# A change to a kernel

A Trainium2 kernel in Tile for eight cores. Each change is traced through the code before it is run; then its result is given, and at the end why.

## The inputs

From the reference program:

~~~python
D_MODEL = 1024
BATCH = 1
SEQ = 2048
DEPTH = 1
CHUNK = 64
GM_BLOCK = 128
GM_HEADS = 4
GM_HEAD_DIM = 128
GM_DIM = GM_HEADS * GM_HEAD_DIM
HG_HEADS = 4
HG_DK = 128
HG_DV = 128
HG_FDIM = HG_HEADS * HG_DK
HG_IDIM = HG_HEADS * HG_DV
N_BRANCH = 2
D_FF = 2816
CONV_W = 3
EPS = 1e-6
TINY = 1e-30
LB_MAX = 0.999
IN_SIZES = (GM_DIM, GM_DIM, HG_FDIM, HG_FDIM, HG_IDIM, HG_IDIM, N_BRANCH * D_MODEL)
IN_COLS = 2 * GM_DIM + 2 * HG_FDIM + 2 * HG_IDIM + N_BRANCH * D_MODEL
kernel_name = "hybrid_gmlp_hgrn2_convffn_trunk"
_drawn_inputs = setup_float32
def setup_float32(seed: int = 0) -> dict:
    key = jax.random.key(0)
    ks = jax.random.split(key, 20)
    f32 = jnp.float32
    def nrm(k, shape, scale):
        return jax.random.normal(k, shape, f32) * scale
    return {
        "x": nrm(ks[0], (BATCH, SEQ, D_MODEL), 1.0),
        "mix_norm": 1.0 + nrm(ks[1], (DEPTH, D_MODEL), 0.05),
        "w_in": nrm(ks[2], (DEPTH, D_MODEL, IN_COLS), D_MODEL ** -0.5),
        "gm_ln_g": 1.0 + nrm(ks[3], (DEPTH, GM_DIM), 0.05),
        "gm_ln_b": nrm(ks[4], (DEPTH, GM_DIM), 0.02),
        "gm_ws": nrm(ks[5], (DEPTH, GM_HEADS, GM_BLOCK, GM_BLOCK), GM_BLOCK ** -0.5),
        "gm_bs": 1.0 + nrm(ks[6], (DEPTH, GM_HEADS, GM_BLOCK), 0.1),
        "hg_lb_logits": nrm(ks[7], (DEPTH, HG_FDIM), 0.5),
        "hg_norm_g": 1.0 + nrm(ks[8], (DEPTH, HG_DV), 0.05),
        "w_br_gm": nrm(ks[9], (DEPTH, GM_DIM, D_MODEL), GM_DIM ** -0.5),
        "w_br_hg": nrm(ks[10], (DEPTH, HG_IDIM, D_MODEL), HG_IDIM ** -0.5),
        "w_out": nrm(ks[11], (DEPTH, D_MODEL, D_MODEL), D_MODEL ** -0.5),
        "ffn_norm": 1.0 + nrm(ks[12], (DEPTH, D_MODEL), 0.05),
        "w_up": nrm(ks[13], (DEPTH, D_MODEL, 2 * D_FF), D_MODEL ** -0.5),
        "conv_w": nrm(ks[14], (DEPTH, CONV_W, 2 * D_FF), CONV_W ** -0.5),
        "conv_b": nrm(ks[15], (DEPTH, 2 * D_FF), 0.02),
        "w_down": nrm(ks[16], (DEPTH, D_FF, D_MODEL), D_FF ** -0.5),
        "final_norm": 1.0 + nrm(ks[17], (D_MODEL,), 0.05),
    }
def setup_float32(seed=0):
    import zlib
    import numpy as np
    out = dict(_drawn_inputs(seed))
    spreads = {}
    factors = {'gm_ln_g': 4.112,
     'gm_ln_b': 8.0,
     'hg_norm_g': 3.474,
     'conv_b': 4.232,
     'gm_bs': 2.955,
     'ffn_norm': 2.711}
    for name, (base, spread) in spreads.items():
        noise = np.random.default_rng([zlib.crc32(name.encode()), seed]).standard_normal(out[name].shape)
        drawn = base * np.exp(spread * noise) if base else spread * noise
        out[name] = __import__('jax').numpy.asarray(drawn.astype(out[name].dtype))
    for name, factor in factors.items():
        out[name] = (out[name] * factor).astype(out[name].dtype)
    return out
def setup_inputs():
    return {k: jnp.asarray(v).astype(jnp.bfloat16) for k, v in setup_float32(0).items()}
~~~

## The kernel

This version passes the check below. Lines that stand in the diff are not repeated here, as marked.

~~~python
import numpy as np
from concourse import mybir, bass
from concourse.masks import make_identity
from concourse.libnrt import PhysicalAddress, get_dma_mask_from_physical, logical_to_physical_core_id
from concourse.kernels.custom_comms.operand import DstId, remote_transfer
AF = mybir.ActivationFunctionType
OP = mybir.AluOpType
F32 = mybir.dt.float32
BF = mybir.dt.bfloat16
D = 1024
TOK = 256
NH = 4
DFF = 2816
EPS = 1e-6
TINY = 1e-30
ALL = [list(range(8))]
def input_shard_spec():
    return {"x": (None, ("core_a", "core_b", "hbm"), None)}
def _rank_table():
    t = np.zeros((8, 128, 24), np.float32)
    for p in range(8):
        for r in range(8):
            t[p, :, r] = 1.0 if r < p else 0.0
            t[p, :, 8 + r] = 0.0 if r < p else 1.0
            t[p, :, 16 + r] = 1.0 if r == p - 1 else 0.0
    return t.reshape(8, 128 * 24)
def _level_masks():
    m = np.zeros((128, 6, 32), np.int32)
    for p in range(128):
        j = p % 32
        for i in range(32):
            m[p, 0, i] = 1 if i == j else 0
            for li, h in enumerate((1, 2, 4, 8, 16)):
                ok = (j // (2 * h) == i // (2 * h)) and (j // h) % 2 == 0 and (i // h) % 2 == 1
                m[p, 1 + li, i] = 1 if ok else 0
    return m
def kernel(tc, ins, outs):
    nc = tc.nc
    PE, V, S, G = nc.tensor, nc.vector, nc.scalar, nc.gpsimd
    out = outs[0]
    x_d = ins["x"]
    w_in = ins["w_in"][0].rearrange("(k p) c -> p k c", p=128)
    w_up = ins["w_up"][0].rearrange("(k p) c -> p k c", p=128)
    w_down = ins["w_down"][0].rearrange("(k p) c -> p k c", p=128)
    w_gm = ins["w_br_gm"][0].rearrange("(k p) c -> p k c", p=128)
# ... lines 46 to 60 stand in the diff
            return t
        def wgrp(w, c0, n=512):
            return wtile(w[:, :, c0:c0 + n])
        xs = sp.tile([128, 2, D], BF, name="xs")
        nc.sync.dma_start(out=xs[:, 0, :], in_=x_d[0, 0:128, :])
# ... lines 66 to 78 stand in the diff
        pid = nc.sync.partition_id()
# ... lines 80 to 85 stand in the diff
        nc.sync.dma_start(out=bs[:], in_=ins["gm_bs"][0].rearrange("(o h) i -> o (h i)", o=1))
        warm = cp.tile([128, 512], BF, name="warm")
        V.memset(warm[:], 0.0)
        ident = cp.tile([128, 128], BF, name="ident")
        make_identity(nc, ident[:])
        ones_r = cp.tile([1, 128], BF, name="ones_r")
        V.memset(ones_r[:], 1.0)
        mhalf = cp.tile([128, 8], F32, name="mhalf")
# ... lines 94 to 161 stand in the diff
            V.tensor_scalar(fg[:, hp, :], fg[:, hp, :], TINY, None, OP.max)
            for h in (2 * pr, 2 * pr + 1):
# ... lines 164 to 234 stand in the diff
                            t0 = b * 128 + s * 32
                            PE.matmul(p[s * 32:(s + 1) * 32, h * 2 + b, :], lhsT=M[:, h, t0:t0 + 32], rhs=M[:, h, t0 + 32:t0 + 64],
# ... lines 237 to 261 stand in the diff
        PE.transpose(pc[:, 184:185], stg[0:1, 6, :], ident[0:1, 0:1])
        V.tensor_copy(cst[:], pc[:, 0:185])
        g2f = cst[:, 176:184]
        gnf = cst[:, 184:185]
# ... lines 266 to 388 stand in the diff
        V.tensor_reduce(hred[:], hsel[:].rearrange("p r c -> p c r"), mybir.AxisListType.X, OP.add)
        V.tensor_copy(h2T[:, :, 0:2], hred[:].rearrange("p (k t) -> p k t", t=2))
        ccx.close()
        es1.close()
        p2 = es.enter_context(tc.tile_pool(name="ffn", bufs=1, reuse_waits="tile"))
        t2p = es.enter_context(tc.tile_pool(name="ffntmp", bufs=4, reuse_waits="tile"))
        actT = p2.tile([128, 22, TOK], BF, name="actT")
        wdt = [p2.tile([128, 4 if i < 5 else 2, D], BF, name=f"wd{i}") for i in range(6)]
# ... lines 397 to 460 stand in the diff
                root = PhysicalAddress.from_phys(logical_to_physical_core_id(base, arm.node_id_4, trn_type="TRN2"))
                def mask_from(r):
                    return get_dma_mask_from_physical(
                        logical_to_physical_core_id(base + r, arm.node_id_4, trn_type="TRN2"), root.phys)
                total = sum(bin(mask_from(r)).count("1") for r in range(8))
                for i, (b, hf) in enumerate(pieces):
                    sl = slice(hf * 512, (hf + 1) * 512)
                    c2.remote_dma_fused([remote_transfer(
                        dst_ids=[DstId(rid=root.rid, pnc=root.pnc)], dma_engine_mask=mask_from(rank),
# ... lines 470 to 477 stand in the diff
~~~

## The check

Each version is built for the chip and then run in the instruction-level simulator with its race detector on. The run must end, and the outputs must be finite and agree with the reference within bounds. A version can fail by a data race, a semaphore race, a deadlock, NaN or inf, wrong values, a read of memory that it has not written, or a refusal by the build. The simulator fills memory that was never written with NaN and refuses most reads of bytes that still belong to an earlier tile. Tile gives a tile its slot at its first write; tiles of one tag take their slots in the order in which the code first writes them, while other ready work may be reordered; a deadlock over slots is found when the kernel is built. The race detector takes semaphore waits and drains, with what follows from them, as order. Queue order serves between TensorE's matmuls and transposes, except in the row-tile case below; on another engine it does not order a compute instruction's write after an earlier compute instruction's read, whatever the distance. It also counts as data races, when nothing orders them, two engines on one PSUM bank and 32-partition quadrant, reads included; two matmuls from different row tiles of one tiling mode into one bank and quadrant; and two Pool instructions in which different Q7 cores both read or both write the same 16 partitions, the cores being counted from each operand's start partition. A wait on an engine's compute instruction covers its earlier compute instructions. Most reads of SBUF or PSUM bytes last written under another tensor's name are refused, padding included.

## Change 1, to the kernel above

~~~diff
--- before.py
+++ after.py
@@ -46,15 +46,24 @@
     w_hg = ins["w_br_hg"][0].rearrange("(k p) c -> p k c", p=128)
     w_o = ins["w_out"][0].rearrange("(k p) c -> p k c", p=128)
     from contextlib import ExitStack
+    ET = mybir.EngineType
     with ExitStack() as es:
         cp = es.enter_context(tc.tile_pool(name="const", bufs=1))
         pp = es.enter_context(tc.tile_pool(name="persist", bufs=1))
         sm_ = es.enter_context(tc.tile_pool(name="small", bufs=8))
         wp = es.enter_context(tc.tile_pool(name="wts", bufs=8))
-        ps = es.enter_context(tc.tile_pool(name="psum", bufs=4, space=bass.MemoryType.PSUM))
+        ps = es.enter_context(tc.tile_pool(name="psum", bufs=2, space=bass.MemoryType.PSUM))
         es1 = ExitStack()
         sp = es1.enter_context(tc.tile_pool(name="act", bufs=1))
         tp = es1.enter_context(tc.tile_pool(name="tmp", bufs=2))
+        ms = ExitStack()
+        ms.enter_context(tc.manual_schedule(engines={ET.PE, ET.Activation, ET.DVE, ET.Pool, ET.SP}))
+        side = [0]
+        def pa4(shape, dt, name):
+            return ps.tile(shape, dt, name=name, tag="a", bufs=4)
+        def pbc(shape, dt, name):
+            side[0] ^= 1
+            return ps.tile(shape, dt, name=name, tag="bc"[side[0]])
         def wtile(src):
             t = wp.tile([128, src.shape[1], src.shape[2]], BF, name="w", tag="w")
             nc.sync.dma_start(out=t[:], in_=src)
@@ -66,13 +75,18 @@
         stg = cp.tile([44, 7, 128], BF, name="stg")
         S.dma_start(out=stg[0:8, 4, :], in_=ins["mix_norm"][0].rearrange("(k p) -> k p", p=128))
         nc.sync.dma_start(out=xs[:, 1, :], in_=x_d[0, 128:256, :])
-        wf = wgrp(w_in, 1536)
+        wfh = []
+        for i in range(2):
+            t = sp.tile([128, 8, 256], BF, name=f"wf{i}")
+            nc.sync.dma_start(out=t[:], in_=w_in[:, :, 1536 + 256 * i:1792 + 256 * i])
+            wfh.append(t)
         nc.sync.dma_start(out=stg[:, 0:3, :], in_=ins["conv_w"][0].rearrange("t (c p) -> c t p", p=128))
         nc.sync.dma_start(out=stg[:, 3, :], in_=ins["conv_b"][0].rearrange("(c p) -> c p", p=128))
         nc.sync.dma_start(out=stg[0:8, 5, :], in_=ins["ffn_norm"][0].rearrange("(k p) -> k p", p=128))
         nc.sync.dma_start(out=stg[0:1, 6, :], in_=ins["hg_norm_g"][:, :])
+        wq = wgrp(w_in, 1024)
         wi = wgrp(w_in, 2048)
-        wq = wgrp(w_in, 1024)
+        wgt = [wgrp(w_in, 3072)]
         mk = cp.tile([128, 6, 32], mybir.dt.int32, name="mk")
         mtab = nc.inline_tensor(_level_masks(), name="level_masks")
         nc.sync.dma_start(out=mk[:], in_=mtab[:, :, :])
@@ -80,6 +94,7 @@
         rt = cp.tile([128, 24], F32, name="rt")
         rtab = nc.inline_tensor(_rank_table(), name="rank_table")
         nc.sync.dma_start(out=rt[:], in_=rtab[bass.ds(pid, 1), :].rearrange("o (p c) -> (o p) c", p=128))
+        wgt.append(wgrp(w_in, 3584))
         wsn = cp.tile([128, 4, 128], BF, name="wsn")
         nc.sync.dma_start(out=wsn[:], in_=ins["gm_ws"][0].rearrange("h i j -> i h j"))
         bs = cp.tile([1, 512], BF, name="bs")
@@ -94,68 +109,85 @@
         V.memset(mhalf[:], -0.5)
         zer = cp.tile([128, TOK], F32, name="zer")
         V.memset(zer[:], 0.0)
-        pwm = ps.tile([128, 512], F32, name="pwm", tag="b")
-        for i in range(10):
+        bs256 = sp.tile([128, NH, TOK], F32, name="bs256", tag="C4")
+        V.memset(bs256[:, :, TOK - 1:TOK], 1.0)
+        AS = sp.tile([128, 8, 32], BF, name="AS")
+        V.memset(AS[:], 0.0)
+        pwm = pa4([128, 512], F32, "pwm")
+        for i in range(9):
             PE.matmul(pwm[:], lhsT=warm[:, 0:128], rhs=warm[:], start=True, stop=True)
         g1f = cp.tile([128, 8], F32, name="g1f")
-        pg = ps.tile([128, 8], BF, name="pg", tag="b")
+        pg = pa4([128, 8], BF, "pg")
         PE.transpose(pg[:], stg[0:8, 4, :], ident[0:8, 0:8])
-        V.tensor_copy(g1f[:], pg[:])
         st_all = sp.tile([128, 8, 520], BF, name="st_all", tag="big1")
         hal_all = sp.tile([128, 8, 16], BF, name="hal_all")
         ccx = ExitStack()
         cc = ccx.enter_context(tc.collective(replica_groups=ALL, shared_outs=[st_all[:], hal_all[:]], sems=2))
-        def rstd(ss, n, scale):
-            V.tensor_scalar(ss, ss, scale, EPS, OP.mult, OP.add)
+        def rpow(ss, n):
             rr = sm_.tile([128, n], F32, name="rr", tag="rr", bufs=8)
             G.tensor_tensor(rr[:], ss, mhalf[:, 0:n], OP.pow)
             return rr
-        def to_T(src, dst, b, g, eng):
+        def stat(name):
+            return sm_.tile([128, 1], F32, name=name, tag="ss", bufs=16)
+        def transp(src, pts):
             for half in range(2):
-                pt = ps.tile([128, 4, 128], BF, name="pt", tag="b")
                 for kk in range(4):
                     kt = half * 4 + kk
-                    PE.transpose(pt[:, kk, :], src[:, kt * 128:(kt + 1) * 128], ident[:])
-                if eng[half] is V:
-                    V.tensor_tensor(dst[:, half * 4:half * 4 + 4, :], pt[:],
-                                    g[:, half * 4:half * 4 + 4].unsqueeze(2).broadcast_to([128, 4, 128]), OP.mult)
-                else:
-                    for kk in range(4):
-                        kt = half * 4 + kk
-                        S.activation(dst[:, kt, :], pt[:, kk, :], AF.Copy, scale=g[:, kt:kt + 1])
+                    PE.transpose(pts[half][:, kk, :], src[:, kt * 128:(kt + 1) * 128], ident[:])
+        def evac_T(pts, dst, g):
+            V.tensor_tensor(dst[:, 0:4, :], pts[0][:], g[:, 0:4].unsqueeze(2).broadcast_to([128, 4, 128]), OP.mult)
+            for kk in range(4):
+                S.activation(dst[:, 4 + kk, :], pts[1][:, kk, :], AF.Copy, scale=g[:, 4 + kk:5 + kk])
         hT = sp.tile([128, 8, TOK], BF, name="hT", tag="B4")
         xn = sp.tile([128, 2, D], BF, name="xn", tag="A4")
+        sts = []
         for b in range(2):
-            junk = tp.tile([128, D], BF, name="junk", tag="junk", bufs=2)
-            ss = sm_.tile([128, 1], F32, name="ss", tag="ss", bufs=8)
+            sA, sB, t = stat("sA"), stat("sB"), stat("t")
+            junk = tp.tile([128, 512], BF, name="junk", tag="junk", bufs=4)
+            S.activation(junk[:], xs[:, b, 0:512], AF.Square, accum_out=sA[:])
+            junk = tp.tile([128, 512], BF, name="junk", tag="junk", bufs=4)
+            V.scalar_tensor_tensor(junk[:], xs[:, b, 512:D], 1.0, xs[:, b, 512:D], OP.mult, OP.mult, accum_out=sB[:])
+            V.tensor_scalar(sB[:], sB[:], 1.0 / D, EPS, OP.mult, OP.add)
+            V.tensor_scalar(t[:], sA[:], 1.0 / D, sB[:], OP.mult, OP.add)
+            sts.append(rpow(t[:], 1))
             if b == 0:
-                S.activation(junk[:], xs[:, b, :], AF.Square, accum_out=ss[:])
-            else:
-                V.scalar_tensor_tensor(junk[:], xs[:, b, :], 1.0, xs[:, b, :], OP.mult, OP.mult, accum_out=ss[:])
-            rr = rstd(ss[:], 1, 1.0 / D)
-            V.tensor_scalar(xn[:, b, :], xs[:, b, :], rr[:], None, OP.mult)
-            to_T(xn[:, b, :], hT[:, :, b * 128:(b + 1) * 128], b, g1f, (V, S))
-        def mmT(dst, w, c, rhs, nk=8, k0=0):
+                V.tensor_copy(g1f[:], pg[:])
+        Bp = sp.tile([128, NH, TOK], F32, name="Bp")
+        G.memset(Bp[:], 1.0)
+        AT = sp.tile([128, NH, 2, 128], BF, name="AT")
+        G.memset(AT[:], 0.0)
+        for b in range(2):
+            for hf in range(2):
+                V.tensor_scalar(xn[:, b, hf * 512:(hf + 1) * 512], xs[:, b, hf * 512:(hf + 1) * 512], sts[b][:], None, OP.mult)
+            pts = [pbc([128, 4, 128], BF, "pt") for _ in range(2)]
+            transp(xn[:, b, :], pts)
+            evac_T(pts, hT[:, :, b * 128:(b + 1) * 128], g1f)
+        def mmT(dst, w, c, rhs, nk=8):
             for kt in range(nk):
                 PE.matmul(dst, lhsT=w[:, kt, c * 128:(c + 1) * 128], rhs=rhs(kt), start=kt == 0, stop=kt == nk - 1)
-        def pair_T(w, rhs=lambda kt: hT[:, kt, :]):
-            for pr in range(2):
-                p = ps.tile([128, 2, TOK], F32, name="pp", tag="a")
-                for c in range(2):
-                    mmT(p[:, c, :], w, pr * 2 + c, rhs)
-                yield pr, p
-        def nat(w):
-            for b in range(2):
-                p = ps.tile([128, 512], F32, name="pn", tag="a")
-                for kt in range(8):
-                    PE.matmul(p[:], lhsT=hT[:, kt, b * 128:(b + 1) * 128], rhs=w[:, kt, :], start=kt == 0, stop=kt == 7)
-                yield b, p
+        def unit_T(w, pr):
+            p = pa4([128, 2, TOK], F32, "pp")
+            for c in range(2):
+                mmT(p[:, c, :], w, pr * 2 + c, lambda kt: hT[:, kt, :])
+            return p
+        def unit_N(w, b):
+            p = pa4([128, 512], F32, "pn")
+            for kt in range(8):
+                PE.matmul(p[:], lhsT=hT[:, kt, b * 128:(b + 1) * 128], rhs=w[:, kt, :], start=kt == 0, stop=kt == 7)
+            return p
         fg = sp.tile([128, NH, TOK], F32, name="fg")
         kk_ = sp.tile([128, NH, TOK], F32, name="kk", tag="D4")
-        bs256 = sp.tile([128, NH, TOK], F32, name="bs256", tag="C4")
-        V.memset(bs256[:, :, TOK - 1:TOK], 1.0)
         kb = sp.tile([128, NH, TOK], BF, name="kb", tag="E2")
-        for pr, p in pair_T(wf):
+        for pr in range(2):
+            if pr == 0:
+                p = pa4([128, 2, TOK], F32, "pp")
+                for b in range(2):
+                    for c in range(2):
+                        mmT(p[:, c, b * 128:(b + 1) * 128], wfh[0], c, lambda kt: hT[:, kt, b * 128:(b + 1) * 128])
+            else:
+                p = pa4([128, 2, TOK], F32, "pp")
+                for c in range(2):
+                    mmT(p[:, c, :], wfh[1], c, lambda kt: hT[:, kt, :])
             hp = slice(2 * pr, 2 * pr + 2)
             S.activation(fg[:, hp, :], p[:], AF.Sigmoid)
             S.activation(kk_[:, hp, :], p[:], AF.Sigmoid, scale=-1.0)
@@ -164,71 +196,54 @@
                 V.tensor_tensor_scan(out=bs256[:, h, 0:TOK - 1][:, ::-1], data0=fg[:, h, 1:TOK][:, ::-1],
                                      data1=zer[:, 0:TOK - 1], initial=1.0, op0=OP.mult, op1=OP.max)
             V.tensor_tensor(kb[:, hp, :], kk_[:, hp, :], bs256[:, hp, :], OP.mult)
-        vv = sp.tile([128, 2, 512], BF, name="vv")
-        for b, p in nat(wi):
-            S.activation(vv[:, b, :], p[:], AF.Copy)
-        kbT = sp.tile([128, NH, 2, 128], BF, name="kbT", tag="F2")
-        pk = ps.tile([128, NH, 2, 128], BF, name="pk", tag="b")
-        for h in range(NH):
-            for b in range(2):
-                PE.transpose(pk[:, h, b, :], kb[:, h, b * 128:(b + 1) * 128], ident[:])
-        V.tensor_copy(kbT[:], pk[:])
-        pS = ps.tile([128, NH, 128], F32, name="pS", tag="b")
-        for h in range(NH):
-            for b in range(2):
-                PE.matmul(pS[:, h, :], lhsT=kbT[:, h, b, :], rhs=vv[:, b, h * 128:(h + 1) * 128], start=b == 0, stop=b == 1)
         st_mine = sp.tile([128, 520], BF, name="st_mine")
         V.tensor_tensor(st_mine[:, 512:520].bitcast(F32), bs256[:, :, 0], fg[:, :, 0], OP.mult)
-        S.activation(st_mine[:, 0:512], pS[:].rearrange("p h e -> p (h e)"), AF.Copy)
-        n = cc.remote_dma_broadcast_einops(st_all[:], st_mine[:], remote_sem=cc.sems[0], repeat="R p f -> S p R f")
-        cc.wait_inc(cc.sems[0], n, acquire=[st_all[:]])
         qq = sp.tile([128, NH, TOK], F32, name="qq", tag="ya")
-        for pr, p in pair_T(wq):
+        Mq = tp.tile([128, NH, TOK], BF, name="Mq", tag="M", bufs=5)
+        Mk = tp.tile([128, NH, TOK], BF, name="Mk", tag="M", bufs=5)
+        S.activation(Mk[:], kk_[:], AF.Copy)
+        for pr in range(2):
+            p = unit_T(wq, pr)
             sg = tp.tile([128, 2, TOK], F32, name="sg", tag="sg")
             S.activation(sg[:], p[:], AF.Sigmoid)
             V.tensor_tensor(qq[:, 2 * pr:2 * pr + 2, :], sg[:], p[:], OP.mult)
         Fp = fg
-        Bp = sp.tile([128, NH, TOK], F32, name="Bp", tag="A4")
-        G.memset(Bp[:], 1.0)
-        AT = sp.tile([128, NH, 2, 128], BF, name="AT")
-        G.memset(AT[:], 0.0)
         ATf = AT[:].rearrange("p h b i -> p (h b) i")
         AX = sp.tile([128, NH, 128], BF, name="AX")
-        AS = sp.tile([128, 8, 32], BF, name="AS")
-        V.memset(AS[:], 0.0)
-        Mq = tp.tile([128, NH, TOK], BF, name="Mq", tag="M", bufs=3)
-        Mk = tp.tile([128, NH, TOK], BF, name="Mk", tag="M", bufs=3)
-        S.activation(Mq[:], qq[:], AF.Copy)
-        S.activation(Mk[:], kk_[:], AF.Copy)
-        def small_level(li, mk_s, mk_m):
-            p = ps.tile([128, 8, 32], F32, name="psm", tag="b")
+        def lv(t, h):
+            return t[:].rearrange("p h t -> p (h t)").rearrange("p (n two s) -> p n two s", two=2, s=h)
+        Ms = {}
+        def lvl_vec(li):
+            hs = 1 << li
+            n = NH * TOK // (2 * hs)
+            M = tp.tile([128, NH, TOK], BF, name="M", tag="M", bufs=5)
+            Ms[li] = M
+            if hs == 1:
+                S.activation(lv(M, hs)[:, :, 0, :], lv(kk_, hs)[:, :, 0, :], AF.Copy)
+            else:
+                G.tensor_tensor(lv(M, hs)[:, :, 0, :], lv(kk_, hs)[:, :, 0, :], lv(Bp, hs)[:, :, 0, :], OP.mult)
+            if hs < 128:
+                G.tensor_tensor(lv(Bp, hs)[:, :, 0, :], lv(Bp, hs)[:, :, 0, :],
+                                lv(Fp, hs)[:, :, 1, hs - 1:hs].broadcast_to([128, n, hs]), OP.mult)
+            V.tensor_tensor(lv(M, hs)[:, :, 1, :], lv(qq, hs)[:, :, 1, :], lv(Fp, hs)[:, :, 1, :], OP.mult)
+            V.tensor_tensor(lv(Fp, hs)[:, :, 1, :], lv(Fp, hs)[:, :, 1, :],
+                            lv(Fp, hs)[:, :, 0, hs - 1:hs].broadcast_to([128, n, hs]), OP.mult)
+        pls = {}
+        def lvl_small(key, mk_s, mk_m):
+            p = pbc([128, 8, 32], F32, "psm")
+            pls[key] = p
             for h in range(NH):
                 for b in range(2):
                     for s in range(4):
                         t0 = b * 128 + s * 32
                         PE.matmul(p[s * 32:(s + 1) * 32, h * 2 + b, :], lhsT=mk_s[:, h, t0:t0 + 32], rhs=mk_m[:, h, t0:t0 + 32],
                                   start=True, stop=True, tile_position=(0, s * 32))
-            V.copy_predicated(AS[:], mk[:, li:li + 1, :].broadcast_to([128, 8, 32]), p[:])
-        small_level(0, Mk, Mq)
-        def lv(t, h):
-            return t[:].rearrange("p h t -> p (h t)").rearrange("p (n two s) -> p n two s", two=2, s=h)
-        for li, hs in enumerate((1, 2, 4, 8, 16, 32, 64, 128)):
-            n = NH * TOK // (2 * hs)
-            M = tp.tile([128, NH, TOK], BF, name="M", tag="M", bufs=3)
-            V.tensor_tensor(lv(M, hs)[:, :, 1, :], lv(qq, hs)[:, :, 1, :], lv(Fp, hs)[:, :, 1, :], OP.mult)
-            if hs == 1:
-                G.tensor_copy(lv(M, hs)[:, :, 0, :], lv(kk_, hs)[:, :, 0, :])
-            else:
-                G.tensor_tensor(lv(M, hs)[:, :, 0, :], lv(kk_, hs)[:, :, 0, :], lv(Bp, hs)[:, :, 0, :], OP.mult)
-            if hs < 128:
-                G.tensor_tensor(lv(Bp, hs)[:, :, 0, :], lv(Bp, hs)[:, :, 0, :],
-                                lv(Fp, hs)[:, :, 1, hs - 1:hs].broadcast_to([128, n, hs]), OP.mult)
-            V.tensor_tensor(lv(Fp, hs)[:, :, 1, :], lv(Fp, hs)[:, :, 1, :],
-                            lv(Fp, hs)[:, :, 0, hs - 1:hs].broadcast_to([128, n, hs]), OP.mult)
-            if hs <= 16:
-                small_level(1 + li, M, M)
-            elif hs == 32:
-                p = ps.tile([128, 8, 32], F32, name="p32", tag="b")
+        def lvl_sel(key):
+            V.copy_predicated(AS[:], mk[:, key:key + 1, :].broadcast_to([128, 8, 32]), pls.pop(key)[:])
+        def lvl_big(li):
+            M = Ms[li]
+            if li == 5:
+                p = pbc([128, 8, 32], F32, "p32")
                 for h in range(NH):
                     for b in range(2):
                         for s in (0, 2):
@@ -237,25 +252,106 @@
                                       start=True, stop=True, tile_position=(0, s * 32))
                 for s in (0, 2):
                     S.activation(ATf[s * 32:(s + 1) * 32, :, (s + 1) * 32:(s + 2) * 32], p[s * 32:(s + 1) * 32, :, :], AF.Copy)
-            elif hs == 64:
-                p = ps.tile([128, 8, 64], F32, name="p64", tag="b")
+            elif li == 6:
+                p = pbc([128, 8, 64], F32, "p64")
                 for h in range(NH):
                     for b in range(2):
                         t0 = b * 128
                         PE.matmul(p[0:64, h * 2 + b, :], lhsT=M[:, h, t0:t0 + 64], rhs=M[:, h, t0 + 64:t0 + 128], start=True, stop=True)
                 S.activation(ATf[0:64, :, 64:128], p[0:64, :, :], AF.Copy)
             else:
-                p = ps.tile([128, NH, 128], F32, name="p128", tag="b")
+                p = pbc([128, NH, 128], F32, "p128")
                 for h in range(NH):
                     PE.matmul(p[:, h, :], lhsT=M[:, h, 0:128], rhs=M[:, h, 128:256], start=True, stop=True)
                 S.activation(AX[:], p[:], AF.Copy)
-            if hs == 16:
-                for s in range(4):
-                    V.tensor_copy(ATf[s * 32:(s + 1) * 32, :, s * 32:(s + 1) * 32], AS[s * 32:(s + 1) * 32, :, :])
+        gts = sp.tile([128, 16, TOK], BF, name="gts", tag="big2")
+        def gate(u):
+            p = unit_T(wgt[u // 2], u % 2)
+            S.activation(gts[:, 2 * u:2 * u + 2, :], p[:], AF.Sigmoid)
+        S.activation(Mq[:], qq[:], AF.Copy)
+        lvl_vec(0)
+        vv = sp.tile([128, 2, 512], BF, name="vv")
+        for b in range(2):
+            p = unit_N(wi, b)
+            S.activation(vv[:, b, :], p[:], AF.Copy)
+        lvl_vec(1)
+        kbT = sp.tile([128, NH, 2, 128], BF, name="kbT", tag="F2")
+        pk = pbc([128, NH, 2, 128], BF, "pk")
+        for h in range(NH):
+            for b in range(2):
+                PE.transpose(pk[:, h, b, :], kb[:, h, b * 128:(b + 1) * 128], ident[:])
+        V.tensor_copy(kbT[:], pk[:])
+        gate(0)
+        pS = pbc([128, NH, 128], F32, "pS")
+        for h in range(NH):
+            for b in range(2):
+                PE.matmul(pS[:, h, :], lhsT=kbT[:, h, b, :], rhs=vv[:, b, h * 128:(h + 1) * 128], start=b == 0, stop=b == 1)
+        S.activation(st_mine[:, 0:512], pS[:].rearrange("p h e -> p (h e)"), AF.Copy)
+        lvl_vec(2)
+        n = cc.remote_dma_broadcast_einops(st_all[:], st_mine[:], remote_sem=cc.sems[0], repeat="R p f -> S p R f")
+        gsync = cp.tile([1, 8], BF, name="gsync")
+        nc.sync.dma_start(out=gsync[:], in_=st_mine[0:1, 0:8])
+        wgt.append(wgrp(w_in, 4096))
+        wgt.append(wgrp(w_in, 4608))
+        wog = wgrp(w_in, 2560)
+        wv = wgrp(w_in, 512)
+        gv = cp.tile([128, 512], BF, name="gv")
+        nc.sync.dma_start(out=gv[:], in_=ins["gm_ln_g"][0].partition_broadcast(128))
+        bv = cp.tile([128, 512], BF, name="bv")
+        nc.sync.dma_start(out=bv[:], in_=ins["gm_ln_b"][0].partition_broadcast(128))
+        wu = wgrp(w_in, 0)
+        wgm = wtile(w_gm)
+        whg = wtile(w_hg)
+        wo = [wgrp(w_o, 0), wgrp(w_o, 512)]
+        lvl_small(0, Mk, Mq)
+        lvl_small(1, Ms[0], Ms[0])
+        lvl_sel(0)
+        lvl_sel(1)
+        gate(1)
+        for li in range(1, 5):
+            lvl_vec(li + 2)
+            lvl_small(1 + li, Ms[li], Ms[li])
+            gate(li + 1)
+            if li >= 2:
+                lvl_sel(li)
+        lvl_sel(5)
+        for s in range(4):
+            V.tensor_copy(ATf[s * 32:(s + 1) * 32, :, s * 32:(s + 1) * 32], AS[s * 32:(s + 1) * 32, :, :])
+        lvl_vec(7)
+        lvl_big(5)
+        gate(6)
+        lvl_big(6)
+        gate(7)
         E = sp.tile([128, NH, TOK], BF, name="E", tag="E2")
         V.tensor_tensor(E[:], qq[:], Fp[:], OP.mult)
+        cc.wait_inc(cc.sems[0], n, acquire=[st_all[:]])
+        dall = sp.tile([128, 8, 4], F32, name="dall")
+        V.tensor_tensor(dall[:], st_all[:, :, 512:520].bitcast(F32), rt[:, 0:8].unsqueeze(2).broadcast_to([128, 8, 4]), OP.mult)
+        V.tensor_tensor(dall[:], dall[:], rt[:, 8:16].unsqueeze(2).broadcast_to([128, 8, 4]), OP.add)
+        cw = sp.tile([128, 7, 4], F32, name="cw")
+        V.memset(cw[:, 6, :], 1.0)
+        for r in range(5, -1, -1):
+            V.tensor_tensor(cw[:, r, :], cw[:, r + 1, :], dall[:, r + 1, :], OP.mult)
+        V.tensor_tensor(cw[:], cw[:], rt[:, 0:7].unsqueeze(2).broadcast_to([128, 7, 4]), OP.mult)
+        Sf = sp.tile([128, NH, 128], F32, name="Sf")
+        Sb = sp.tile([128, NH, 128], BF, name="Sb")
+        def fold(h):
+            V.tensor_scalar(Sf[:, h, :], st_all[:, 0, h * 128:(h + 1) * 128], cw[:, 0, h:h + 1], None, OP.mult)
+            for r in range(1, 7):
+                dst = Sb if r == 6 else Sf
+                V.scalar_tensor_tensor(dst[:, h, :], st_all[:, r, h * 128:(h + 1) * 128], cw[:, r, h:h + 1], Sf[:, h, :], OP.mult, OP.add)
+        og = sp.tile([128, 2, 512], BF, name="og")
+        def ogate(b):
+            p = unit_N(wog, b)
+            sg = tp.tile([128, 512], F32, name="sg", tag="sg")
+            S.activation(sg[:], p[:], AF.Sigmoid)
+            V.tensor_tensor(og[:, b, :], sg[:], p[:], OP.mult)
+        fold(0)
+        fold(1)
+        ogate(0)
+        lvl_big(7)
         cst = cp.tile([128, 4 * 44 + 9], F32, name="cst")
-        pc = ps.tile([128, 4 * 44 + 10], BF, name="pc", tag="b")
+        pc = pbc([128, 4 * 44 + 10], BF, "pc")
         for t in range(4):
             PE.transpose(pc[:, t * 44:(t + 1) * 44], stg[:, t, :], ident[0:44, 0:44])
         PE.transpose(pc[:, 176:184], stg[0:8, 5, :], ident[0:8, 0:8])
@@ -266,123 +362,153 @@
         def cwf(t, c):
             return cst[:, t * 44 + c:t * 44 + c + 1]
         wsT = cp.tile([128, 4, 128], BF, name="wsT")
-        ptw = ps.tile([128, 4, 128], BF, name="ptw", tag="b")
+        ptw = pbc([128, 4, 128], BF, "ptw")
         for h in range(4):
             PE.transpose(ptw[:, h, :], wsn[:, h, :], ident[:])
         V.tensor_copy(wsT[:], ptw[:])
         V.memset(wsT[64:128, :, 0:64], 0.0)
-        gts = sp.tile([128, 16, TOK], BF, name="gts", tag="big2")
-        for gi in range(4):
-            wg = wgrp(w_in, 3072 + 512 * gi)
-            for pr, p in pair_T(wg):
-                S.activation(gts[:, gi * 4 + 2 * pr:gi * 4 + 2 * pr + 2, :], p[:], AF.Sigmoid)
-        wog = wgrp(w_in, 2560)
-        og = sp.tile([128, 2, 512], BF, name="og")
-        for b, p in nat(wog):
-            sg = tp.tile([128, 512], F32, name="sg", tag="sg")
-            S.activation(sg[:], p[:], AF.Sigmoid)
-            V.tensor_tensor(og[:, b, :], sg[:], p[:], OP.mult)
-        gv = cp.tile([128, 512], BF, name="gv")
-        nc.sync.dma_start(out=gv[:], in_=ins["gm_ln_g"][0].partition_broadcast(128))
-        bv = cp.tile([128, 512], BF, name="bv")
-        nc.sync.dma_start(out=bv[:], in_=ins["gm_ln_b"][0].partition_broadcast(128))
-        wv = wgrp(w_in, 512)
+        fold(2)
+        ogate(1)
+        fold(3)
         vln = sp.tile([128, 2, 512], BF, name="vln")
-        for b, p in nat(wv):
+        ug = sp.tile([128, NH, TOK], BF, name="ug", tag="G2")
+        bT = sp.tile([128, NH, TOK], BF, name="bT", tag="F2")
+        aT = sp.tile([128, NH, TOK], BF, name="aT", tag="H2")
+        vst = {}
+        def vstat(b):
+            p = unit_N(wv, b)
             ge = tp.tile([128, 512], F32, name="ge", tag="ge")
             S.activation(ge[:], p[:], AF.Gelu)
             st6 = tp.tile([128, 6], F32, name="st6", tag="st6")
             V.bn_stats(st6[:], ge[:])
             mv = tp.tile([128, 2], F32, name="mv", tag="mv")
             V.bn_aggr(mv[:], st6[:])
-            rs = rstd(mv[:, 1:2], 1, 1.0)
+            V.tensor_scalar(mv[:, 1:2], mv[:, 1:2], EPS, None, OP.add)
+            vst[b] = (ge, mv, rpow(mv[:, 1:2], 1))
+        def vnorm(b):
+            ge, mv, rs = vst[b]
             gb = tp.tile([128, 512], BF, name="gb", tag="gb")
             V.tensor_scalar(gb[:], ge[:], mv[:, 0:1], rs[:], OP.subtract, OP.mult)
             V.tensor_tensor(gb[:], gb[:], gv[:], OP.mult)
             V.tensor_tensor(vln[:, b, :], gb[:], bv[:], OP.add)
-        wu = wgrp(w_in, 0)
-        ug = sp.tile([128, NH, TOK], BF, name="ug", tag="G2")
-        for pr, p in pair_T(wu):
+        def ugelu(pr):
+            p = unit_T(wu, pr)
             S.activation(ug[:, 2 * pr:2 * pr + 2, :], p[:], AF.Gelu)
-        dall = sp.tile([128, 8, 4], F32, name="dall")
-        V.tensor_tensor(dall[:], st_all[:, :, 512:520].bitcast(F32), rt[:, 0:8].unsqueeze(2).broadcast_to([128, 8, 4]), OP.mult)
-        V.tensor_tensor(dall[:], dall[:], rt[:, 8:16].unsqueeze(2).broadcast_to([128, 8, 4]), OP.add)
-        Sf = sp.tile([128, NH, 128], F32, name="Sf")
-        Sb = sp.tile([128, NH, 128], BF, name="Sb")
-        V.tensor_scalar(Sf[:], st_all[:, 0, 0:512].rearrange("p (h e) -> p h e", h=4), rt[:, 0:1], None, OP.mult)
-        for r in range(1, 7):
-            sm = tp.tile([128, NH, 128], BF, name="sm", tag="sm")
-            V.tensor_scalar(sm[:], st_all[:, r, 0:512].rearrange("p (h e) -> p h e", h=4), rt[:, r:r + 1], None, OP.mult)
-            for h in range(NH):
-                dst = Sb if r == 6 else Sf
-                V.scalar_tensor_tensor(dst[:, h, :], Sf[:, h, :], dall[:, r, h:h + 1], sm[:, h, :], OP.mult, OP.add)
-        bT = sp.tile([128, NH, TOK], BF, name="bT", tag="F2")
-        for b in range(2):
-            po = ps.tile([128, NH, 128], F32, name="po", tag="b")
+        hgo = {}
+        def hg_out(b):
+            po = pbc([128, NH, 128], F32, "po")
             for h in range(NH):
                 hs_ = slice(h * 128, (h + 1) * 128)
                 PE.matmul(po[:, h, :], lhsT=AT[:, h, b, :], rhs=vv[:, b, hs_], start=True, stop=False)
                 if b == 1:
                     PE.matmul(po[:, h, :], lhsT=AX[:, h, :], rhs=vv[:, 0, hs_], start=False, stop=False)
                 PE.matmul(po[:, h, :], lhsT=E[:, h, b * 128:(b + 1) * 128], rhs=Sb[:, h, :], start=False, stop=True)
-            sq = tp.tile([128, NH, 128], F32, name="sq", tag="sq", bufs=1)
+            sq = tp.tile([128, NH, 128], F32, name="sq", tag="sq", bufs=2)
             S.activation(sq[:], po[:], AF.Square)
-            ms = tp.tile([128, NH], F32, name="ms", tag="ms")
-            V.tensor_reduce(ms[:], sq[:], mybir.AxisListType.X, OP.add)
-            rm = rstd(ms[:], NH, 1.0 / 128.0)
+            m4 = tp.tile([128, NH], F32, name="m4", tag="m4")
+            V.tensor_reduce(m4[:], sq[:], mybir.AxisListType.X, OP.add)
+            V.tensor_scalar(m4[:], m4[:], 1.0 / 128.0, EPS, OP.mult, OP.add)
+            hgo[b] = (po, rpow(m4[:], NH))
+        def hg_norm(b):
+            po, rm = hgo[b]
             bn = tp.tile([128, NH, 128], BF, name="bn", tag="bn")
             for h in range(NH):
                 V.scalar_tensor_tensor(bn[:, h, :], po[:, h, :], rm[:, h:h + 1], og[:, b, h * 128:(h + 1) * 128], OP.mult, OP.mult)
-            pt2 = ps.tile([128, NH, 128], BF, name="pt2", tag="b")
+            hgo[b] = bn
+        def hg_T(b):
+            bn = hgo[b]
+            pt2 = pbc([128, NH, 128], BF, "pt2")
             for h in range(NH):
                 PE.transpose(pt2[:, h, :], bn[:, h, :], ident[:])
             V.tensor_scalar(bT[:, :, b * 128:(b + 1) * 128], pt2[:], gnf, None, OP.mult)
-        aT = sp.tile([128, NH, TOK], BF, name="aT", tag="H2")
+        vstat(0)
+        vstat(1)
+        vnorm(0)
+        hg_out(0)
+        ugelu(0)
+        vnorm(1)
+        hg_norm(0)
+        hg_out(1)
+        ugelu(1)
+        dmy = sm_.tile([128, 1], F32, name="dmy", tag="dmy", bufs=1)
+        S.activation(dmy[:], mhalf[:, 0:1], AF.Silu)
+        hg_T(0)
+        hg_norm(1)
         for h in range(NH):
-            pm = ps.tile([128, TOK], F32, name="pm", tag="a")
+            pm = pa4([128, TOK], F32, "pm")
             for b in range(2):
                 PE.matmul(pm[:, b * 128:(b + 1) * 128], lhsT=vln[:, b, h * 128:(h + 1) * 128], rhs=wsT[:, h, :], start=True, stop=False)
                 PE.matmul(pm[:, b * 128:(b + 1) * 128], lhsT=ones_r[:], rhs=bs[:, h * 128:(h + 1) * 128], start=False, stop=True)
             V.tensor_tensor(aT[:, h, :], pm[:], ug[:, h, :], OP.mult)
-        wgm = wtile(w_gm)
-        whg = wtile(w_hg)
+        hg_T(1)
         yT = sp.tile([128, 8, TOK], BF, name="yT", tag="C4")
         ya = sp.tile([128, 8, TOK], BF, name="ya", tag="ya")
         for c in range(8):
-            pa = ps.tile([128, TOK], F32, name="pa", tag="a")
+            pa = pa4([128, TOK], F32, "pa")
             mmT(pa[:], wgm, c, lambda kt: aT[:, kt, :], nk=4)
             V.tensor_tensor(ya[:, c, :], pa[:], gts[:, c, :], OP.mult)
         for c in range(8):
-            pb = ps.tile([128, TOK], F32, name="pb", tag="a")
+            pb = pa4([128, TOK], F32, "pb")
             mmT(pb[:], whg, c, lambda kt: bT[:, kt, :], nk=4)
             t2 = tp.tile([128, TOK], BF, name="t2", tag="t2", bufs=3)
             V.tensor_tensor(t2[:], pb[:], gts[:, 8 + c, :], OP.mult)
             G.tensor_tensor(yT[:, c, :], ya[:, c, :], t2[:], OP.add)
-        wo = [wgrp(w_o, 0), wgrp(w_o, 512)]
         xm = pp.tile([128, 2, D], F32, name="xm")
         h2n = sp.tile([128, 2, D], BF, name="h2n", tag="D4")
         h2T = pp.tile([128, 8, 2 + TOK], BF, name="h2T")
         halo = sp.tile([128, 16], BF, name="halo")
-        for b in (1, 0):
-            ss2 = tp.tile([128, 2], F32, name="ss2", tag="ss2")
-            for hf in range(2):
-                sl = slice(hf * 512, (hf + 1) * 512)
-                p = ps.tile([128, 512], F32, name="pw", tag="a")
-                for kt in range(8):
-                    PE.matmul(p[:], lhsT=yT[:, kt, b * 128:(b + 1) * 128], rhs=wo[hf][:, kt, :], start=kt == 0, stop=kt == 7)
-                V.tensor_tensor(xm[:, b, sl], p[:], xs[:, b, sl], OP.add)
-                junk = tp.tile([128, D], BF, name="junk", tag="junk", bufs=2)
-                S.activation(junk[:, 0:512], xm[:, b, sl], AF.Square, accum_out=ss2[:, hf:hf + 1])
-            ss = sm_.tile([128, 1], F32, name="ss", tag="ss", bufs=8)
-            V.tensor_tensor(ss[:], ss2[:, 0:1], ss2[:, 1:2], OP.add)
-            rr = rstd(ss[:], 1, 1.0 / D)
-            V.tensor_scalar(h2n[:, b, 0:512], xm[:, b, 0:512], rr[:], None, OP.mult)
-            S.activation(h2n[:, b, 512:D], xm[:, b, 512:D], AF.Copy, scale=rr[:])
-            to_T(h2n[:, b, :], h2T[:, :, 2 + b * 128:2 + (b + 1) * 128], b, g2f, (V, S))
-            if b == 1:
-                V.tensor_copy(halo[:].rearrange("p (k t) -> p k t", t=2), h2T[:, :, TOK:TOK + 2])
-                n = cc.remote_dma_broadcast_einops(hal_all[:], halo[:], remote_sem=cc.sems[1], repeat="R p f -> S p R f")
-                cc.wait_inc(cc.sems[1], n, acquire=[hal_all[:]])
+        wst = {}
+        def wout(b, hf, mid=None):
+            sl = slice(hf * 512, (hf + 1) * 512)
+            p = pa4([128, 512], F32, "pw")
+            for kt in range(8):
+                if kt == 5 and mid is not None:
+                    mid()
+                PE.matmul(p[:], lhsT=yT[:, kt, b * 128:(b + 1) * 128], rhs=wo[hf][:, kt, :], start=kt == 0, stop=kt == 7)
+            V.tensor_tensor(xm[:, b, sl], p[:], xs[:, b, sl], OP.add)
+            junk = tp.tile([128, 512], BF, name="junk", tag="junk", bufs=4)
+            s = stat("s")
+            S.activation(junk[:], xm[:, b, sl], AF.Square, accum_out=s[:])
+            if hf == 0:
+                V.tensor_scalar(s[:], s[:], 1.0 / D, EPS, OP.mult, OP.add)
+                wst[b] = s
+            else:
+                t = stat("t")
+                V.tensor_scalar(t[:], s[:], 1.0 / D, wst[b][:], OP.mult, OP.add)
+                rr = rpow(t[:], 1)
+                V.tensor_scalar(h2n[:, b, 0:512], xm[:, b, 0:512], rr[:], None, OP.mult)
+                S.activation(h2n[:, b, 512:D], xm[:, b, 512:D], AF.Copy, scale=rr[:])
+        def h2tr(b):
+            pts = [ps.tile([128, 4, 128], BF, name="pt", tag="b") for _ in range(2)]
+            transp(h2n[:, b, :], pts)
+            evac_T(pts, h2T[:, :, 2 + b * 128:2 + (b + 1) * 128], g2f)
+        wout(1, 0)
+        wout(1, 1)
+        wout(0, 0)
+        wout(0, 1, mid=lambda: h2tr(1))
+        V.tensor_copy(halo[:].rearrange("p (k t) -> p k t", t=2), h2T[:, :, TOK:TOK + 2])
+        nh = cc.remote_dma_broadcast_einops(hal_all[:], halo[:], remote_sem=cc.sems[1], repeat="R p f -> S p R f")
+        wup = {}
+        def load_up(c4):
+            n = 512 if c4 < 5 else 256
+            wup[c4] = (wgrp(w_up, c4 * 512, n), wgrp(w_up, DFF + c4 * 512, n))
+        load_up(0)
+        NPRE = 3
+        zt = [0]
+        def ztile():
+            zt[0] = (zt[0] + 1) % 3
+            if zt[0] == 0:
+                return ps.tile([128, 2 + TOK], F32, name="pz", tag="c")
+            return pa4([128, 2 + TOK], F32, "pz")
+        pre = {}
+        for c in range(NPRE):
+            pre[c] = []
+            for k in range(2):
+                p = ztile()
+                pre[c].append(p)
+                mmT(p[:, 130:258], wup[0][k], c, lambda kt: h2T[:, kt, 130:258])
+        h2tr(0)
+        cc.wait_inc(cc.sems[1], nh, acquire=[hal_all[:]])
         hsel = sp.tile([128, 8, 16], F32, name="hsel")
         V.tensor_tensor(hsel[:], hal_all[:], rt[:, 16:24].unsqueeze(2).broadcast_to([128, 8, 16]), OP.mult)
         hred = sp.tile([128, 16], F32, name="hred")
@@ -397,64 +523,82 @@
         fo = [p2.tile([128, D], BF, name=f"fo{b}") for b in range(2)]
         fn = p2.tile([128, D], BF, name="fn")
         oall = [p2.tile([128, 8, D], BF, name=f"oall{b}") for b in range(2)]
-        acc = [[ps.tile([128, 512], F32, name="acc", tag="b") for _ in range(2)] for _ in range(2)]
-        def conv(c, w, col):
-            p = ps.tile([128, 2 + TOK], F32, name="pz", tag="a")
-            mmT(p[:], w, col, lambda kt: h2T[:, kt, :])
-            t = t2p.tile([128, TOK], F32, name="cz", tag="cz", bufs=4)
+        acc0 = [ps.tile([128, 512], F32, name="acc", tag="b") for _ in range(2)]
+        def conv(c, p):
+            t = t2p.tile([128, TOK], F32, name="cz", tag="cz", bufs=6)
             S.activation(t[:], p[:, 2:2 + TOK], AF.Identity, bias=cwf(3, c), scale=cwf(2, c))
             V.scalar_tensor_tensor(t[:], p[:, 1:1 + TOK], cwf(1, c), t[:], OP.mult, OP.add)
             V.scalar_tensor_tensor(t[:], p[:, 0:TOK], cwf(0, c), t[:], OP.mult, OP.add)
             return t
-        def down(b, kt, hf):
-            PE.matmul(acc[b][hf][:], lhsT=actT[:, kt, b * 128:(b + 1) * 128], rhs=wdt[kt // 4][:, kt % 4, hf * 512:(hf + 1) * 512],
+        def down(dst, b, kt, c0, n):
+            PE.matmul(dst, lhsT=actT[:, kt, b * 128:(b + 1) * 128], rhs=wdt[kt // 4][:, kt % 4, c0:c0 + n],
                       start=kt == 0, stop=kt == 21)
-        for c4 in range(6):
-            n = 512 if c4 < 5 else 256
-            wg_ = wgrp(w_up, c4 * 512, n)
-            wv_ = wgrp(w_up, DFF + c4 * 512, n)
-            nc.sync.dma_start(out=wdt[c4][:], in_=w_down[:, c4 * 4:c4 * 4 + n // 128, :])
-            for cc_ in range(n // 128):
-                c = c4 * 4 + cc_
-                tg = conv(c, wg_, cc_)
-                tv = conv(22 + c, wv_, cc_)
-                sg = t2p.tile([128, TOK], BF, name="sgf", tag="sgf", bufs=3)
-                S.activation(sg[:], tg[:], AF.Silu)
-                G.tensor_tensor(actT[:, c, :], sg[:], tv[:], OP.mult)
-                if c >= 2:
-                    for hf in range(2):
-                        down(0, c - 2, hf)
+        def load_down(c4):
+            n = 4 if c4 < 5 else 2
+            nc.sync.dma_start(out=wdt[c4][:], in_=w_down[:, c4 * 4:c4 * 4 + n, :])
+        load_down(0)
+        for c in range(22):
+            c4, j = divmod(c, 4)
+            if j == 0 and c4 < 5:
+                load_up(c4 + 1)
+                load_down(c4 + 1)
+            if c < NPRE:
+                for k in range(2):
+                    mmT(pre[c][k][:, 2:130], wup[0][k], c, lambda kt: h2T[:, kt, 2:130])
+                for k in range(2):
+                    mmT(pre[c][k][:, 0:2], wup[0][k], c, lambda kt: h2T[:, kt, 0:2])
+                pz = pre[c]
+            else:
+                pz = []
+                for k in range(2):
+                    p = ztile()
+                    mmT(p[:], wup[c4][k], j, lambda kt: h2T[:, kt, :])
+                    pz.append(p)
+            tg = conv(c, pz[0])
+            tv = conv(22 + c, pz[1])
+            sg = t2p.tile([128, TOK], BF, name="sgf", tag="sgf", bufs=3)
+            S.activation(sg[:], tg[:], AF.Silu)
+            G.tensor_tensor(actT[:, c, :], sg[:], tv[:], OP.mult)
+            if c >= 3:
+                for hf in range(2):
+                    down(acc0[hf][:], 0, c - 3, hf * 512, 512)
         nc.sync.dma_start(out=fn[:], in_=ins["final_norm"][:].partition_broadcast(128))
-        for kt in (20, 21):
+        for kt in (19, 20, 21):
             for hf in range(2):
-                down(0, kt, hf)
-        for b in range(2):
-            G.memset(oall[b][:], 0.0)
-        def finish(b):
-            s2 = sm_.tile([128, 2], F32, name="s2", tag="s2")
-            for hf in range(2):
-                sl = slice(hf * 512, (hf + 1) * 512)
-                V.tensor_tensor(xm[:, b, sl], acc[b][hf][:], xm[:, b, sl], OP.add)
-                junk = t2p.tile([128, 512], BF, name="junk", tag="junk", bufs=2)
-                S.activation(junk[:], xm[:, b, sl], AF.Square, accum_out=s2[:, hf:hf + 1])
-            ss = sm_.tile([128, 1], F32, name="ss", tag="ss")
-            V.tensor_tensor(ss[:], s2[:, 0:1], s2[:, 1:2], OP.add)
-            V.tensor_scalar(ss[:], ss[:], 1.0 / D, EPS, OP.mult, OP.add)
-            sq_ = sm_.tile([128, 1], F32, name="sq_", tag="sq_")
-            S.activation(sq_[:], ss[:], AF.Sqrt)
-            rr = sm_.tile([128, 1], F32, name="rr", tag="rr")
+                down(acc0[hf][:], 0, kt, hf * 512, 512)
+        def fin_part(b, src, c0, n, prev):
+            sl = slice(c0, c0 + n)
+            V.tensor_tensor(xm[:, b, sl], src, xm[:, b, sl], OP.add)
+            junk = t2p.tile([128, 512], BF, name="junk", tag="junk", bufs=2)
+            s = stat("s")
+            S.activation(junk[:, 0:n], xm[:, b, sl], AF.Square, accum_out=s[:])
+            V.tensor_tensor(xm[:, b, sl], xm[:, b, sl], fn[:, sl], OP.mult)
+            t = stat("t")
+            V.tensor_scalar(t[:], s[:], 1.0 / D, EPS if prev is None else prev[:], OP.mult, OP.add)
+            return t
+        def fin_scale(b, t):
+            sq_ = stat("sq_")
+            S.activation(sq_[:], t[:], AF.Sqrt)
+            rr = stat("rr_")
             V.reciprocal(rr[:], sq_[:])
-            for hf in range(2):
-                sl = slice(hf * 512, (hf + 1) * 512)
-                V.scalar_tensor_tensor(fo[b][:, sl], xm[:, b, sl], rr[:], fn[:, sl], OP.mult, OP.mult)
-        finish(0)
-        for kt in range(22):
-            for hf in range(2):
-                down(1, kt, hf)
-        finish(1)
+            V.tensor_scalar(fo[b][:, 0:512], xm[:, b, 0:512], rr[:], None, OP.mult)
+            S.activation(fo[b][:, 512:D], xm[:, b, 512:D], AF.Copy, scale=rr[:])
+        t = None
+        for hf in range(2):
+            t = fin_part(0, acc0[hf][:], hf * 512, 512, t)
+        fin_scale(0, t)
+        t = None
+        for c0, n in ((0, 512), (512, 256), (768, 256)):
+            a = pa4([128, n], F32, "acc1")
+            for kt in range(22):
+                down(a[:], 1, kt, c0, n)
+            t = fin_part(1, a[:], c0, n, t)
+        fin_scale(1, t)
+        ms.close()
         pieces = [(b, hf) for b in range(2) for hf in range(2)]
+        ov = out.rearrange("o (r b p) d -> p (o r) b d", r=8, b=2)
         with tc.collective(replica_groups=ALL, shared_outs=[o[:] for o in oall], sems=4) as c2:
-            for arm in tc.SwitchCoreId([mybir.EngineType.Pool], n=256):
+            for arm in tc.SwitchCoreId([ET.Pool, ET.SP], n=256):
                 lg = int(arm.logical)
                 rank = lg % 8
                 base = lg - rank
@@ -470,8 +614,6 @@
                         remote_sem=c2.sems[i].sem, src=fo[b][:, sl], dst=oall[b][:, rank, sl])])
                 if rank == 0:
                     for i, (b, hf) in enumerate(pieces):
-                        c2.wait_inc(c2.sems[i], total, acquire=[oall[b][:, :, hf * 512:(hf + 1) * 512]])
-        ov = out.rearrange("o (r b p) d -> p (o r) b d", r=8, b=2)
-        for b, hf in pieces:
-            sl = slice(hf * 512, (hf + 1) * 512)
-            nc.sync.dma_start(out=ov[:, :, b, sl], in_=oall[b][:, :, sl])
+                        sl = slice(hf * 512, (hf + 1) * 512)
+                        c2.wait_inc(c2.sems[i], total, acquire=[oall[b][:, :, sl]])
+                        nc.sync.dma_start(out=ov[:, :, b, sl], in_=oall[b][:, :, sl])
~~~

### Trace

1. Hunks in order.
 - Pools: `ps` goes to `bufs=2`, with tags "a" (4), "b" and "c" through `pa4`/`pbc`. `manual_schedule` opens over five engines.
 - Loads: `wf` becomes two `wf{i}` tiles in `sp`, and the tag "w" order changes.
 - Norm: `rpow`, `stat` (tag "ss", 16), `transp`, `evac_T`. `Bp` leaves tag A4; memsets move up.
 - HGRN: `lvl_vec`/`lvl_small`/`lvl_sel`/`lvl_big`, "M" with 5 bufs, gates interleaved, `gsync`, loads moved, `wait_inc` later, `cw` and `fold` new.
 - Middle: `vstat`, `hg_out`, `hg_T`, `dmy`.
 - Output projection and FFN: `wout` with `mid`, `h2tr`, `pre`, `ztile`, `acc0`/`acc1`.
 - Tail: `fin_part`, the `oall` memsets removed, the out DMA moved into the rank 0 arm.

2. PSUM space. Tags a, b and c take 4 + 2 + 2 = 8 banks. The largest tiles are `[128, 512]` F32 and `pk` `[128,4,2,128]` BF, 2 KiB each. This fits exactly.

3. SBUF in bytes per partition. `sp`, with 8192 for `wf0`/`wf1` and 4096 for the separate `Bp`, is about 80608. `tp` is about 32352 (M 10240, junk, sg, ge and sq 4096 each). `wp` is 65536, `cp` about 11156, `pp` 12320, `small` a few hundred. The total is near 202200. The Trainium skill gives about 208 KiB usable, 212992. About 10 KiB remains. After `es1.close()`, `p2` plus `t2p` is about 103 KiB, less than the 110 KiB released.

4. Slots of "w". Order: wq, wi, wgt0, wgt1, wgt2, wgt3, wog, wv fill eight. `wu` takes wq's slot and `wgm` takes wi's; both are read earlier in the code. `whg` takes wgt0's slot, yet `gate(1)` stands after that load. Does this close a cycle? SP stops at `whg` until PE does `gate(1)`. That gate needs `hT`, wgt0 and an "a" slot that DVE frees. Before it on PE stand `lvl_small(0)` and `lvl_small(1)`, which need Mk, Mq and M0. `lvl_sel` on DVE needs `mk`, loaded much earlier. None of these needs a later SP load, so with order kept per engine there is no cycle. `wo[0]` waits for gates 2 and 3, `wo[1]` for 4 and 5; wgt2 and wgt3 are already issued. `load_up(0)` takes wgt3 and wog, `load_up(1)` wv and wu, `load_up(2)` wgm and whg, `load_up(3)` both wo tiles. `load_up(4)` at c=12 takes `wup[0]`, last used at c=3.

5. Slots of "M". First writes run Mk, Mq, M0, M1, M2. M3 at li=1 takes Mk's slot after `lvl_small(0, Mk, Mq)`; M4 takes Mq's; M5 M0's; M6 M1's after `lvl_small(2)`; M7 M2's after `lvl_small(3)`. Each release stands ahead of its claimant.

6. Tags b and c. `side` starts at 0, so the first tile is "c". Tag c: pt, pt, pk, psm0, psm2, psm4, p32, p128, ptw, po1, pt2(1), then pz. Tag b: pt, pt, pS, psm1, psm3, psm5, p64, pc, po0, pt2(0), four h2tr tiles, acc0 twice. psm4 needs psm0's slot: `lvl_sel(0)` is earlier. psm5 needs psm1's: `lvl_sel(1)` is earlier. pt2(0) needs pc's slot while po0 is live: the cst copy is earlier. `acc0` follows both `h2tr` evacuations.

7. `ztile` gives a, a, c, a, a, c: four "a" and two "c" tiles for six live pre tiles. At c=3 the two "a" slots come from `pre[0]`, read by `conv` at c=0. No cycle. `zt` goes on 1, 2, 0 and stays within this order.

8. Do the three groups in one `pz` bank harm each other? Groups 130:258, 2:130 and 0:2 each complete before the next starts. The Trainium skill's PSUM page says `first_mm` clears bits and not data, so finished columns stay. `wout`'s `mid` puts transposes between kt 4 and kt 5 of a group, but into tag b, other banks. Two heads in one bank also run in turn. Different engines on one bank: `conv` reads with Activation, then DVE depends on that result; `evac_T` gives each engine its own bank.

9. h2T readers. Columns 130:258 come from `h2tr(1)`, before `pre`; 2:130 from `h2tr(0)`; 0:2 from `hred` before c=0. The halo copies 256:258 from `h2tr(1)`. All are written first.

10. Level values. At levels 1 to 6 the M halves use old Bp and Fp; Pool reads `Fp[..., 1, hs-1]` for Bp before DVE's in-place Fp update, a WAR that Tile tracks. `bs256[:, :, 0] * fg[:, :, 0]` stands before `lvl_vec(0)`, so it reads unmodified fg. Selection keys 0, 1, 2, 3, 4, 5 are each allocated and popped once, and the diagonal copy follows `lvl_sel(5)`. Cross blocks (levels 5, 6) go to other columns of AT after its memset.

11. `fold`. The old recursion gives the sum over r of st_r·rt_r times dall_j for j from r+1 to 6. `cw[6]=1`, `cw[r]=cw[r+1]*dall[r+1]`, then times `rt[:, 0:7]`: equal. All four folds stand before `hg_out`, so `Sb` is written for all heads. `n` is not overwritten between the send and `wait_inc`; `lvl_vec`'s n is local.

12. Norms. `t = sA/D + (sB/D + EPS)` adds EPS once. In `fin_part` EPS enters at the first part only; b=1 has parts 512, 256, 256. Scaling xm by `fn` follows the Square that reads it. `down` covers kt 0..18 in the loop, then 19, 20, 21; `wd5` is indexed 0 and 1. Gate index `2*u` equals the old `gi*4+2*pr`.

13. Engine legality. Pool operands are all SBUF, as the Trainium skill demands for GpSimd. DVE takes at most one PSUM tensor in `ogate`, `hg_norm` and `fin_part`. `dmy` takes Silu of a memset value and is not read. `gsync` reads `st_mine[0:1, 0:8]`, written by Activation before.

14. Cross-core order. Each core sends its state before waiting for `cc.sems[0]`, and its halo before `cc.sems[1]`. The send needs pS, which needs kbT and vv, none behind a collective wait. No core waits for `cc.sems[0]` or `cc.sems[1]` before its own send on that semaphore.

15. `oall` without memset. Who writes it before a read? Rank 0 alone reads, after `c2.wait_inc(... acquire=[oall[b][:, :, sl]])`, when all eight ranks have filled that piece. Other ranks no longer read it, as the DMA sits inside `if rank == 0`. `st_all` likewise has no memset and is declared in `shared_outs`. Do peers write into bytes an earlier tile still holds? That rests on the collective's ready signal, whose code is not printed. Other ranks' `out` stays unwritten; earlier they stored zeros from the memset, which already differed from the reference, so their copies cannot have been compared. SP is added to the `SwitchCoreId` engines, which covers its DMA.

16. Weighing. No slot cycle, wrong index, stale read or bank clash was found. The riskiest new access is rank 0's read of an `oall` never written locally, closed by the `acquire` of the same slice ahead of the DMA. Second is `whg` loaded ahead of `gate(1)`, closed because PE's path to that gate needs no later SP load. The forecast is a pass.

Verdict before the run: it passes the check (chance of passing: 73 in 100).

### Result

The version passed the check.

## Why change 1 passed

A near version deadlocked:

~~~text
concourse.bass_interp.DeadlockException: Deadlock detected!
Tile pt_1368 (needed by I-1373, InstMatmult from kernel.py::136) is waiting for a slot of tag 'c' of pool 'psum' (bufs=2); all of that tag's slots are held by pz_1331, pz_1358.
If the tiles on a line above must be live at the same time, raise bufs= for their tag or give some of them another tag.
Core 0, ins I-1374, InstMatmult from kernel.py::136 deadlocked waiting for instruction I-1373, InstMatmult from kernel.py::136 to start in instruction I-1374
Core 0, ins I-1375, InstMatmult from kernel.py::136 deadlocked waiting for instruction I-1373, InstMatmult from kernel.py::136 to start in instruction I-1375
[cut]
~~~

From that version to this one:

~~~diff
--- before.py
+++ after.py
@@ -480,5 +480,5 @@
                 S.activation(h2n[:, b, 512:D], xm[:, b, 512:D], AF.Copy, scale=rr[:])
         def h2tr(b):
-            pts = [pbc([128, 4, 128], BF, "pt") for _ in range(2)]
+            pts = [ps.tile([128, 4, 128], BF, name="pt", tag="b") for _ in range(2)]
             transp(h2n[:, b, :], pts)
             evac_T(pts, h2T[:, :, 2 + b * 128:2 + (b + 1) * 128], g2f)
~~~

The tightest place is `h2tr(0)`, which runs while the `pre` tiles are live. `ztile` gives the six tiles for `NPRE = 3` the tags a, a, c, a, a, c, so four "a" and two "c" slots are full. Each holds only columns 130:258. It is freed by `conv`, which reads it after the groups 2:130 and 0:2. Group 2:130 reads the `h2T` columns that `h2tr(0)` writes.

In the near version `pts` came from `pbc`. The code makes 21 `pbc` calls before `h2tr`, so each `h2tr` pair there got "b", then "c". The second tile of `h2tr(0)` then waited for a "c" slot; the message names `pt_1368`, with all slots held by `pz_1331` and `pz_1358`. Those two could not be released before `pt_1368` was evacuated, hence a cycle.

The line `ps.tile([128, 4, 128], BF, name="pt", tag="b")` puts both tiles in "b", which `pre` does not use. `h2tr(1)` is evacuated into `h2T` without needing `pre`, so `h2tr(0)` finds two slots, and `acc0` takes them afterwards.

The rule, from the message and the code: a tile must not need a slot whose holders can be released only after that tile is used.

On a chip. No chip run of this version is shown, and a pass in the simulator leaves that open.

The trace in hindsight. Steps 6 and 7 together decided it: step 6 puts "four h2tr tiles" in tag b, and step 7 gives `pre` all the "a" and "c" slots. Neither states the link that mattered, that `h2tr(0)` must find a slot while `pre` is live, and step 16 ranks `oall` and `whg` as riskier. The pass settles the `whg` slot doubt of step 4 and the check's acceptance of `oall` without a memset. Step 15 rested on an unprinted ready signal, and its remark on uncompared copies is an inference. Step 4 rested on order kept per engine.

To carry over. When tiles are filled early and held across a later step that feeds their completion, list the slots they hold per tag and check that the later step's tiles use a tag with free slots, counting the parity of any alternating allocator.
